# A change to a kernel

A Trainium2 kernel in Tile. Each change is traced through the code before it is run; then its result is given, and at the end why.

## The reference

~~~python
import jax, jax.numpy as jnp
from jax import lax
import numpy as np
D_MODEL = 1024
BATCH = 1
SEQ = 1024
DEPTH = 1
CHUNK = 64
Q_BLOCK = 128
HEAD_DIM = 64
FOX_HEADS = 8
SB_HEADS = 8
FOX_WIDTH = FOX_HEADS * HEAD_DIM
SB_WIDTH = SB_HEADS * HEAD_DIM
MIX_WIDTH = FOX_WIDTH + SB_WIDTH
IN_SPLITS = (FOX_WIDTH, FOX_WIDTH, FOX_WIDTH, FOX_WIDTH, FOX_HEADS,
             SB_WIDTH, SB_WIDTH, SB_WIDTH, SB_WIDTH)
IN_WIDTH = 4 * FOX_WIDTH + FOX_HEADS + 4 * SB_WIDTH
DEEPNORM_ALPHA = (2.0 * DEPTH) ** 0.25
DEEPNORM_BETA = (8.0 * DEPTH) ** -0.25
LN_EPS = 1e-5
kernel_name = "hybrid_fox_stickbreaking_deepnorm_adaln"
def _layer_norm(x, gain=None, bias=None):
    xf = x.astype(jnp.float32)
    mu = jnp.mean(xf, axis=-1, keepdims=True)
    var = jnp.mean(jnp.square(xf - mu), axis=-1, keepdims=True)
    y = (xf - mu) * lax.rsqrt(var + LN_EPS)
    if gain is not None:
        y = y * gain.astype(jnp.float32) + bias.astype(jnp.float32)
    return y
def _split_columns(h):
    outs, off = [], 0
    for w in IN_SPLITS:
        outs.append(h[..., off:off + w])
        off += w
    return outs
def _to_heads(t, n_heads):
    b, s, _ = t.shape
    return t.reshape(b, s, n_heads, HEAD_DIM).transpose(0, 2, 1, 3)
def _from_heads(t):
    b, h, s, d = t.shape
    return t.transpose(0, 2, 1, 3).reshape(b, s, h * d)
def _fox_block(q, k, v, f_q, f_k, q_pos, k_pos):
    scale = HEAD_DIM ** -0.5
    s = jnp.einsum('bhqd,bhkd->bhqk', q, k).astype(jnp.float32) * scale
    s = s + (f_q[..., :, None] - f_k[..., None, :])
    causal = k_pos[None, :] <= q_pos[:, None]
    s = jnp.where(causal, s, -jnp.inf)
    p = jax.nn.softmax(s, axis=-1)
    return jnp.einsum('bhqk,bhkd->bhqd', p.astype(v.dtype), v)
def _stick_breaking_block(q, k, v, q_pos, k_pos):
    scale = HEAD_DIM ** -0.5
    z = jnp.einsum('bhqd,bhkd->bhqk', q, k).astype(jnp.float32) * scale
    strict = k_pos[None, :] < q_pos[:, None]
    log_beta = jax.nn.log_sigmoid(z)
    log_keep = jnp.where(strict, jax.nn.log_sigmoid(-z), 0.0)
    later = lax.cumsum(log_keep, axis=3, reverse=True) - log_keep
    w = jnp.where(strict, jnp.exp(log_beta + later), 0.0)
    return jnp.einsum('bhqk,bhkd->bhqd', w.astype(v.dtype), v)
def setup_inputs(seed: int = 0) -> dict:
    key = jax.random.key(seed)
    ks = jax.random.split(key, 16)
    x = jax.random.normal(ks[0], (BATCH, SEQ, D_MODEL), jnp.float32)
    c = jax.random.normal(ks[1], (BATCH, D_MODEL), jnp.float32)
    w_ada = jax.random.normal(ks[2], (DEPTH, D_MODEL, 3 * D_MODEL), jnp.float32) * (0.5 * D_MODEL ** -0.5)
    b_ada = 0.02 * jax.random.normal(ks[3], (DEPTH, 3 * D_MODEL), jnp.float32)
    col_scale = []
    for idx, w in enumerate(IN_SPLITS):
        is_value = idx in (2, 6)
        col_scale.append(jnp.full((w,), DEEPNORM_BETA if is_value else 1.0, jnp.float32))
    col_scale = jnp.concatenate(col_scale)
    w_in = jax.random.normal(ks[4], (DEPTH, D_MODEL, IN_WIDTH), jnp.float32) * (D_MODEL ** -0.5) * col_scale
    b_f = 2.0 + 0.5 * jax.random.normal(ks[5], (DEPTH, FOX_HEADS), jnp.float32)
    w_out = jax.random.normal(ks[6], (DEPTH, MIX_WIDTH, D_MODEL), jnp.float32) * (MIX_WIDTH ** -0.5) * DEEPNORM_BETA
    ln_g = 1.0 + 0.02 * jax.random.normal(ks[7], (DEPTH, D_MODEL), jnp.float32)
    ln_b = 0.02 * jax.random.normal(ks[8], (DEPTH, D_MODEL), jnp.float32)
    return {"x": x, "c": c, "w_ada": w_ada, "b_ada": b_ada, "w_in": w_in, "b_f": b_f,
            "w_out": w_out, "ln_g": ln_g, "ln_b": ln_b}
def reference(x, c, w_ada, b_ada, w_in, b_f, w_out, ln_g, ln_b):
    dtype = x.dtype
    seq = x.shape[1]
    n_blocks = seq // Q_BLOCK
    pos = jnp.arange(seq, dtype=jnp.int32)
    for layer in range(DEPTH):
        mod = jax.nn.silu(c) @ w_ada[layer] + b_ada[layer]
        shift = mod[:, :D_MODEL]
        scale = mod[:, D_MODEL:2 * D_MODEL]
        gate = mod[:, 2 * D_MODEL:]
        u = (_layer_norm(x) * (1.0 + scale[:, None, :].astype(jnp.float32))
             + shift[:, None, :].astype(jnp.float32)).astype(dtype)
        h = u @ w_in[layer]
        fq, fk, fv, fg, ff, sq, sk, sv, sg = _split_columns(h)
        log_f = jax.nn.log_sigmoid(ff.astype(jnp.float32) + b_f[layer].astype(jnp.float32))
        f_cum = jnp.cumsum(log_f, axis=1).transpose(0, 2, 1)
        fq, fk, fv = _to_heads(fq, FOX_HEADS), _to_heads(fk, FOX_HEADS), _to_heads(fv, FOX_HEADS)
        sq, sk, sv = _to_heads(sq, SB_HEADS), _to_heads(sk, SB_HEADS), _to_heads(sv, SB_HEADS)
        fox_out, sb_out = [], []
        for i in range(n_blocks):
            qs, ke = i * Q_BLOCK, (i + 1) * Q_BLOCK
            q_pos, k_pos = pos[qs:ke], pos[:ke]
            fox_out.append(_fox_block(fq[:, :, qs:ke], fk[:, :, :ke], fv[:, :, :ke],
                                      f_cum[:, :, qs:ke], f_cum[:, :, :ke], q_pos, k_pos))
            sb_out.append(_stick_breaking_block(sq[:, :, qs:ke], sk[:, :, :ke], sv[:, :, :ke],
                                                q_pos, k_pos))
        y_fox = _from_heads(jnp.concatenate(fox_out, axis=2)) * jax.nn.silu(fg)
        y_sb = _from_heads(jnp.concatenate(sb_out, axis=2)) * jax.nn.silu(sg)
        y = jnp.concatenate([y_fox, y_sb], axis=-1) @ w_out[layer]
        resid = DEEPNORM_ALPHA * x.astype(jnp.float32) + gate[:, None, :].astype(jnp.float32) * y.astype(jnp.float32)
        x = _layer_norm(resid, ln_g[layer], ln_b[layer]).astype(dtype)
    return x
_drawn_inputs = setup_inputs
def setup_inputs(seed=0):
    import zlib
    import numpy as np
    out = dict(_drawn_inputs(seed))
    spreads = {}
    factors = {'b_ada': 8.0, 'b_f': 64.0, 'ln_g': 8.19, 'ln_b': 8.56}
    for name, (base, spread) in spreads.items():
        noise = np.random.default_rng([zlib.crc32(name.encode()), seed]).standard_normal(out[name].shape)
        drawn = base * np.exp(spread * noise) if base else spread * noise
        out[name] = __import__('jax').numpy.asarray(drawn.astype(out[name].dtype))
    for name, factor in factors.items():
        out[name] = (out[name] * factor).astype(out[name].dtype)
    return out
~~~

## The kernel

This version passes the check below. Parts that the changes do not touch are left out, as marked.

~~~python
from contextlib import ExitStack
import concourse.bass as bass
import concourse.tile as tile
from concourse import mybir
from concourse.masks import make_identity
from concourse._compat import with_exitstack
F32 = mybir.dt.float32
F32R = mybir.dt.float32r
AF = mybir.ActivationFunctionType
ALU = mybir.AluOpType
P = 128
SEQ = 1024
D = 1024
NB = 8
NPAIR = 8
# ... lines 16 to 22 left out
def tile_hybrid_layer(
# ... lines 24 to 35 left out
    w_out: bass.AP,
# ... lines 37 to 39 left out
):
    nc = tc.nc
    cp = ctx.enter_context(tc.tile_pool(name="const", bufs=1))
    sb = ctx.enter_context(tc.tile_pool(name="sb", bufs=1))
    ps = ctx.enter_context(tc.tile_pool(name="ps", bufs=1, space=bass.MemoryType.PSUM))
    dr = ctx.enter_context(tc.tile_pool(name="dr", bufs=1, space=bass.MemoryType.DRAM))
    def big(tag, bufs, name, dt=F32, shape=None):
        return sb.tile(shape or [P, 1024], dt, tag=tag, bufs=bufs, name=name)
    def att_tile(name, dt=F32):
        return big("att", 6, name, dt)
    def pt_tile(which, name, dt=F32R, shape=None):
        return big("pth" if which == 0 else "ptl", 3, name, dt, shape)
    def acc_tile(name):
        return ps.tile([P, 512], F32, tag="acc", bufs=2, name=name)
    def pv_tile(name, other=False):
        return ps.tile([P, 512], F32, tag="fl" if other else "pv", bufs=1, name=name)
    def t_tile(name):
        return ps.tile([P, 512], F32, tag="T", bufs=2, name=name)
    def s_tile(name):
        return ps.tile([P, 2, 512], F32, tag="S", bufs=1, name=name)
    RING = 5
# ... lines 61 to 68 stand in the diff
        stack = ExitStack()
        for i in instructions:
            stack.enter_context(tc.issue_after(i.ins))
        return stack
    ident = cp.tile([P, P], F32, tag="ident", name="ident")
    make_identity(nc, ident)
    causal = cp.tile([P, P], F32, tag="causal", name="causal")
    nc.gpsimd.memset(causal, 0.0)
    nc.gpsimd.affine_select(out=causal, in_=causal, pattern=[[-1, P]], base=0,
                            channel_multiplier=1, compare_op=ALU.is_ge, fill=MASKED)
    ones = cp.tile([P, 1], F32, tag="ones", name="ones")
    nc.gpsimd.memset(ones, 1.0)
    half = cp.tile([P, 1], F32R, tag="half", name="half")
    nc.gpsimd.memset(half.bitcast(F32), 0.5)
    qz = [[cp.tile([P, P], F32R, tag=f"qz{h}{b}", name=f"qz{h}{b}") for b in range(2)] for h in range(2)]
# ... lines 84 to 98 stand in the diff
    def ring_w(key):
        return [sb.tile([P, 528], F32R, tag=tag, bufs=RING, name=f"{tag}_{key}") for tag in ("whi", "wlo")]
    def fetch_w(key, src, n, scale=None, home=None):
        raw = raw_tile(f"raw_{key}")[:, :n]
        nc.sync.dma_start(raw, src)
        if scale is not None:
            nc.gpsimd.tensor_tensor(raw, raw, scale, op=ALU.mult)
        hi, lo = home or ring_w(key)
        nc.gpsimd.tensor_scalar(hi[:, :n], raw, 1.0, 1.0, op0=ALU.mult, op1=ALU.mult)
        nc.gpsimd.tensor_tensor(lo[:, :n], raw, hi.bitcast(F32)[:, :n], op=ALU.subtract)
        return hi, lo
    def fetch_half(p, m, h):
        return fetch_w(f"{p}_{m}_{h}", w_qkg[p, m, h], 512)
# ... lines 112 to 116 left out
    c_sb = cp.tile([P, NB], F32, tag="c_sb", name="c_sb")
    nc.scalar.dma_start(c_sb, c_t)
    xt, wss_sb = [], []
    def load_x(t):
        xi = att_tile(f"x_{t}") if t < 6 else pt_tile(0, f"x_{t}", F32)
        nc.sync.dma_start(xi, x[t * P:(t + 1) * P, :])
        xt.append(xi)
    def load_ss(kb):
        t = sb.tile([P, 2, D], F32, tag="v", bufs=3, name=f"wss_{kb}")
        for a in ((0, 1), (1, 2)):
            nc.sync.dma_start(t[:, a[0]:a[1], :], w_ss[kb, :, a[0]:a[1], :])
        wss_sb.append(t)
    bss_sb = cp.tile([P, NB, 2], F32, tag="bss", name="bss_sb")
    sc = cp.tile([P, NB], F32, tag="sc", name="sc")
    nc.scalar.activation(sc, c_sb, AF.Sigmoid)
    nc.gpsimd.tensor_tensor(sc, sc, c_sb, op=ALU.mult)
# ... lines 133 to 137 left out
    def ln_finish(st, name, with_eps=False):
        mv = sb.tile([P, 2], F32, tag="mv", bufs=3, name=f"mv_{name}")
        joined["last"] = nc.vector.bn_aggr(mv, st)
        rs = sb.tile([P, 2], F32, tag="rs", bufs=3, name=f"rs_{name}")
# ... lines 142 to 161 left out
    def norm_x(t, a=0, b=D):
        mv, rs = norm[t]
        xs = xt[t][:, a:b]
        if t in NORM_ON:
            return NORM_ON[t].tensor_scalar(xs, xs, mv[:, 0:1], rs[:, 0:1], op0=ALU.subtract, op1=ALU.mult)
        return nc.scalar.activation(xs, xs, AF.Identity, scale=rs[:, 0:1], bias=rs[:, 1:2])
    def mod_term(kb, i):
        w = wss_sb[kb][:, i, :].rearrange("p (a b) -> p a b", a=2)
        return nc.vector.tensor_tensor_reduce(out=w, in0=sc_all, in1=w, op0=ALU.mult, op1=ALU.add, scale=1.0,
                                              scalar=bss_sb[:, kb, i:i + 1], accum_out=modc[:, kb, i:i + 1])
    xT = {}
    def u_turn(kb, a=0, b=512, tp=None, tiles=None):
        tp = xT[kb, a] = tp or t_tile(f"xT_{kb}_{a}")
        for t in tiles or range(a // P, b // P):
            nc.tensor.transpose(tp[:, t * P - a:t * P - a + P], xt[t][:, kb * P:(kb + 1) * P], ident)
    def u_high(kb, a=0, b=512):
        return nc.scalar.activation(u_hi[kb][:, a:b], xT[kb, a][:, :b - a], AF.Identity,
                                    scale=modc[:, kb, 0:1], bias=modc[:, kb, 1:2])
    def u_full(kb, a=0, b=512):
        full = xT[kb, a][:, :b - a]
        return nc.scalar.activation(full, full, AF.Identity, scale=modc[:, kb, 0:1], bias=modc[:, kb, 1:2])
# ... lines 183 to 185 left out
    def u_rest(kb, a=0, b=512):
        return nc.vector.tensor_tensor(u_lo[kb][:, a:b], xT.pop((kb, a))[:, :b - a],
                                       u_hi[kb].bitcast(F32)[:, a:b], op=ALU.subtract)
    def evac_q(p, ch, acc, qst, heads):
        s = slice(ch * 512, ch * 512 + 512)
        for h in heads:
            r = slice(h * HD, h * HD + HD)
            o = slice((1 - h) * HD, (1 - h) * HD + HD)
            nc.scalar.activation(qst[h][r, s], acc[r, :], AF.Copy, scale=SCALE)
            nc.vector.scalar_tensor_tensor(qst[h][o, s], acc[r, :], SCALE, qst[h].bitcast(F32)[r, s],
                                           op0=ALU.mult, op1=ALU.subtract)
    def evac_k(p, ch, acc, kst, klo, heads):
        s = slice(ch * 512, ch * 512 + 512)
        for h in heads:
            r = slice(h * HD, h * HD + HD)
            o = slice((1 - h) * HD, (1 - h) * HD + HD)
            first = nc.scalar.copy(kst[h][r, s], acc[r, :])
            kf = kst[h].bitcast(F32)
            nc.sync.dma_start(kf[o, s], kf[r, s])
            if p not in CASTS_FIRST:
                last = nc.vector.tensor_tensor(klo[r, s], acc[r, :], kf[r, s], op=ALU.subtract)
        if p in CASTS_FIRST:
            for h in heads:
                r = slice(h * HD, h * HD + HD)
                last = nc.vector.tensor_tensor(klo[r, s], acc[r, :], kst[h].bitcast(F32)[r, s], op=ALU.subtract)
# ... lines 211 to 218 stand in the diff
        s = slice(ch * 512, ch * 512 + 512)
        nc.tensor.matmul(acc, hi[:, c], u_hi[kt][:, s], start=(kt == 0), stop=False)
        nc.tensor.matmul(acc, hi[:, c], u_lo[kt][:, s], start=False, stop=False)
        nc.tensor.matmul(acc, lo[:, c], u_hi[kt][:, s], start=False, stop=(kt == NB - 1))
    qst, kst, klo, sgt, vt = {}, {}, {}, {}, {}
    def make_q(p):
        qst[p] = [big("q", 4, f"q_{p}_{h}", F32R) for h in range(2)]
    def make_k(p):
        kst[p] = [big("k", 4, f"k_{p}_{h}", F32R) for h in range(2)]
        klo[p] = big("kl", 2, f"kl_{p}", F32R)
    def make_g(p):
        sgt[p] = big("sg", 2, f"sg_{p}")
    def evac_m(p, m, ch, acc, heads=(0, 1)):
        if m == 0:
            evac_q(p, ch, acc, qst[p], heads)
        elif m == 1:
            return evac_k(p, ch, acc, kst[p], klo[p], heads)
        else:
            evac_g(p, ch, acc, sgt[p])
    def gen_m(p, m):
        tiles = fetch_m(p, m)
        yield
        (make_q, make_k, make_g)[m](p)
        for ch in ((1, 0) if m == 2 and p >= 4 else (0, 1)):
            acc = acc_tile(f"m_{p}_{m}_{ch}")
            for kt in range(NB):
                m_step(acc, tiles, kt, ch)
                if kt == NB - 1:
                    evac_m(p, m, ch, acc)
                if kt % 2 == 1:
                    yield
    fsb = cp.tile([P, 8, NB], F32, tag="fsb", name="fsb")
    flf = cp.tile([P, 1 + 8 * NB], F32, tag="flf", name="flf")
    nc.gpsimd.memset(flf[:, 0:1], 0.0)
    later = cp.tile([P, 8, NB], F32, tag="later", name="later")
    nc.gpsimd.memset(later, 1.0)
    nc.gpsimd.memset(later[:, :, 0:1], 0.0)
    def make_v(g):
        for p in (2 * g, 2 * g + 1):
            vt[p] = sb.tile([P, NB, 256], F32R, tag="v", bufs=3, name=f"v_{p}")
    v_last = []
    def v_tile(g, t, acc, quarters):
        n = 264 if g == 1 else 256
        ts_ = slice(t * P, (t + 1) * P)
        for kt in range(NB):
            hi, lo = quarters[kt // 2]
            s = slice((kt % 2) * n, (kt % 2) * n + n)
            nc.tensor.matmul(acc[:, :n], u_hi[kt][:, ts_], hi[:, s], start=(kt == 0), stop=False)
            nc.tensor.matmul(acc[:, :n], u_lo[kt][:, ts_], hi[:, s], start=False, stop=False)
# ... lines 268 to 279 left out
    def gen_v(g, quarters=None, tiles=range(NB)):
        n = 264 if g == 1 else 256
        if quarters is None:
            quarters = []
            for h in range(4):
                src = w_vf[h] if g == 1 else w_v[g - (g > 1), h]
# ... lines 286 to 389 left out
    def att_transpose(u):
# ... lines 391 to 393 left out
        for g in range((i // 4) + 1):
# ... lines 395 to 398 left out
            hi, lo = st_pt[p, h, j, g]
# ... lines 400 to 403 left out
            t3 = tp[:, :n * P].rearrange("p (a b) -> p a b", a=n)
# ... lines 405 to 408 left out
        acc = pv_tile(f"pv_{p}_{h}_{j}")
# ... lines 410 to 432 left out
    def chain(gens):
        for g in gens:
            yield from g
    def beside(main, side):
        for x_ in main:
            next(side, None)
            yield
        for _ in side:
            pass
    START = ((0, 0), (0, 1), (0, 2), (1, 0), (1, 1))
    NW = 4
    xt_early = t_tile("xT_early")
    acc0 = [t_tile("st_q0"), acc_tile("st_k0"), acc_tile("st_g0"), pv_tile("st_q1"), pv_tile("st_k1", True)]
    raw_w, split, split_at, used = {}, {}, {}, [0]
# ... lines 447 to 453 left out
    def load_w4(kb, n=1):
        raw = start_raw(n).rearrange("p (m c) -> p m c", m=NW)
        src = w_qkg.rearrange("p m h k c -> (p m) h k c")[0:NW, kb // 4, :, kb % 4 * P:(kb % 4 + n) * P]
# ... lines 457 to 459 left out
    def load_w1(h):
        raw = start_raw(1)
        nc.sync.dma_start(raw, w_qkg[START[NW][0], START[NW][1], h])
        raw_w["h", h] = raw.rearrange("p (m c) -> p m c", m=4)
    def start_split(key):
        n = len(split)
        if n < RING:
            hi, lo = ring_w(f"st{n}")
        else:
            home = (pt_tile(1, f"hw_{n}") if n < RING + 3 else pt_tile(0, f"hw_{n}") if n == RING + 3
                    else big("sg", 2, f"hw_{n}", F32R))
            hi, lo = home[:, :512], home[:, 512:]
        split[key] = hi, lo
# ... lines 473 to 477 left out
    def start_steps(ns, accs, kb, a=0, b=512, parts=(0, 1)):
        s = slice(a, b)
        w = {}
        for n in ns:
            hi, lo = split[("k", kb) if n < NW else ("h", kb // 4)]
            at = n if n < NW else kb % 4
# ... lines 484 to 488 left out
        if 1 in parts:
            for n in ns:
                nc.tensor.matmul(accs[n], w[n][0], u_lo[kb][:, s], start=False, stop=(kb == NB - 1))
    def busy(n):
        for _ in range(n):
# ... lines 494 to 528 left out
    with after(rounded):
        norm_x(3, FIRST, D)
    start_split(("k", 1))
    load_ss(4)
    load_w4(4, 2)
    for p in range(2):
        make_q(p)
        make_k(p)
# ... lines 537 to 544 stand in the diff
            v0_home.update({m: (home[:, 2 * m], home[:, 2 * m + 1]) for m in range(2)})
        v0_raw[n] = start_raw(1)
        nc.sync.dma_start(v0_raw[n], w_v[0, n])
    def v0_split(n):
        hi, lo = v0_w[n] = v0_home[n]
        nc.scalar.copy(hi, v0_raw[n])
        nc.gpsimd.tensor_tensor(lo, v0_raw[n], hi.bitcast(F32), op=ALU.subtract)
    for kb in range(NB):
# ... lines 553 to 559 left out
        start_steps(ALL[:4], acc0, kb, parts=(0,))
        u_turn(kb + 1, tp=xt_early if kb else acc0[NW])
        with after(split_at["k", kb + 1][0]):
            high = u_high(kb + 1)
        if kb == 0:
            with after(high):
                start_split(("h", 0))
            high = split_at["h", 0][0]
        with after(high):
# ... lines 569 to 575 left out
        if kb == 0:
            start_steps(ALL[:4], acc0, kb, parts=(1,))
        else:
            if kb == 1:
                start_steps(ALL[4:], acc0, 0)
            start_steps(ALL[4:], acc0, kb, parts=(0,))
            start_steps(ALL, acc0, kb, parts=(1,))
# ... lines 583 to 614 left out
    def gate_term(kt, h):
        s = slice(h * 512, h * 512 + 512)
        if kt == 0:
            nc.gpsimd.tensor_scalar(gate[:, s], wg[kt][:, s], sc[:, 0:1], 1.0, op0=ALU.mult, op1=ALU.mult)
        else:
            nc.gpsimd.tensor_scalar(wg[kt][:, s], wg[kt][:, s], sc[:, kt:kt + 1], 1.0, op0=ALU.mult, op1=ALU.mult)
            nc.gpsimd.tensor_tensor(gate[:, s], gate[:, s], wg[kt][:, s], op=ALU.add)
    def gen_gate():
        parts = [pt_tile(0, f"gate_{x}") for x in range(2)]
        nc.scalar.copy(parts[0], gate)
        nc.gpsimd.tensor_tensor(parts[1], gate, parts[0].bitcast(F32), op=ALU.subtract)
        for _ in range(GATE):
            yield
        for h in range(2):
            s = slice(h * 512, h * 512 + 512)
            gp = t_tile(f"gate_{h}")
            for part in range(2):
                nc.tensor.matmul(gp, half.to_broadcast([P, P]), parts[part][:, s], start=(part == 0), stop=(part == 1))
            nc.vector.scalar_tensor_tensor(gate[:, s], bg[:, s], 0.5, gp, op0=ALU.mult, op1=ALU.add)
            yield
# ... lines 635 to 639 left out
    def v_first(t, acc):
        for _ in v_tile(0, t, acc, v0_w):
            pass
    v_first(0, late_acc[:, 0, :])
    with after(*v_last):
        for t in (5, 6, 7):
            norm_x(t)
    v_first(1, t_tile("v_0_1"))
    v_first(2, late_acc[:, 1, :])
# ... lines 649 to 654 stand in the diff
        if kb + 2 < NB:
            rounded = late_round(kb + 2)
        start_steps(range(2), acc1, kb, 512, 1024)
        if kb < 4:
            load_gate(kb)
            gate_term(kb, 0)
            gate_term(kb, 1)
        if kb == 3:
# ... lines 663 to 668 left out
            nc.sync.dma_start(bg, b_gate.to_broadcast([P, D]))
# ... lines 670 to 674 left out
    for n in range(5):
# ... lines 676 to 679 left out
        if n == 2:
            floor.append(ps.tile([P, 512], F32, tag="fl", bufs=1, name="floor"))
            nc.vector.memset(floor[0][:, :512 - P], 0.0)
            nc.scalar.copy(floor[0][:, 512 - P:], ident)
    bf_sb = cp.tile([P, 8], F32, tag="bf", name="bf_sb")
# ... lines 685 to 688 left out
    def gen_forget():
        logs = forget_logs()
        for _ in range(FROW):
            yield
        yield from forget_rows(logs)
    wop = {}
    def load_op(name, jp, tags):
        o = OPS.index(name)
        pair = []
        for x_ in range(2):
            tag = tags[x_]
            t = big(tag, {"q": 4, "k": 4, "pth": 3, "ptl": 3}.get(tag, 1), f"w{name}_{jp}_{x_}", F32R)
            nc.sync.dma_start(t.bitcast(F32), wo_dr[o, x_, jp])
            pair.append(t)
        wop[name, jp] = pair
    def w_of(name, j, a=0, b=512):
        at = j % 2 * 512
        return (t[:, at + a:at + b] for t in wop[name, j // 2])
    LOW, HIGH = slice(0, 512), slice(512, 1024)
    def take(key, src):
# ... lines 709 to 799 stand in the diff
        nc.sync.dma_start(lgb[0][0], ln_g.to_broadcast([P, D]))
        nc.sync.dma_start(lgb[0][1], ln_b.to_broadcast([P, D]))
    ps_ln = []
    def ln_to_psum():
        both = s_tile("ps_gain")
        ps_ln.append([both[:, c, :] for c in range(2)])
        ps_ln.append([t_tile(f"ps_bias_{c}") for c in range(2)])
        for i in range(2):
# ... lines 808 to 855 stand in the diff
        acc = acc[:, :b - a]
        nc.tensor.matmul(acc, yh, hi, start=j == 0, stop=False)
        nc.tensor.matmul(acc, yl, hi, start=False, stop=False)
        nc.tensor.matmul(acc, yh, lo, start=False, stop=j == 3)
    lower, upper, c1, u2 = {}, {}, {}, []
    def load_rows(t):
        lower[t] = big("k" if t < 2 else "q", 4, f"r_{4 + t}")
        nc.sync.dma_start(lower[t], x[(4 + t) * P:(5 + t) * P, :])
# ... lines 864 to 871 stand in the diff
            stats[t] = sb.tile([P, 3, 6], F32, tag="st", bufs=3, name=f"st_b{t}")[:, :n, :]
        nc.vector.bn_stats(stats[t][:, h, :], r[:, s])
    def lower_done(t):
        r, row = lower[t], 4 + t
        def small(name):
            return sb.tile([P, 2], F32, tag="rs", bufs=3, name=f"{name}_{row}")
        sums, rs, squares = small("sums"), small("rs"), [pv_tile(f"sq_{x_}_{row}", x_) for x_ in range(2)]
        mv = sb.tile([P, 2], F32, tag="mv", bufs=3, name=f"mv_{row}")
        nc.scalar.activation(r, r, AF.Identity, accum_out=sums[:, 0:1])
        nc.gpsimd.tensor_scalar(mv[:, 0:1], sums[:, 0:1], -1.0 / D, 1.0, op0=ALU.mult, op1=ALU.mult)
        for x_, s in enumerate((LOW, HIGH)):
            nc.scalar.activation(squares[x_], r[:, s], AF.Square, bias=mv[:, 0:1],
                                 accum_out=(sums[:, 1:2], mv[:, 1:2])[x_])
        nc.gpsimd.tensor_tensor(rs[:, 0:1], sums[:, 1:2], mv[:, 1:2], op=ALU.add)
        nc.gpsimd.tensor_scalar(rs[:, 0:1], rs[:, 0:1], 1.0 / D, EPS, op0=ALU.mult, op1=ALU.add)
        nc.gpsimd.tensor_tensor(rs[:, 0:1], rs[:, 0:1], mhalf, op=ALU.pow)
        nc.gpsimd.tensor_tensor(rs[:, 1:2], mv[:, 0:1], rs[:, 0:1], op=ALU.mult)
        nc.scalar.activation(r, r, AF.Identity, scale=rs[:, 0:1], bias=rs[:, 1:2])
    def lower_out(t):
        r, row = lower[t], 4 + t
        for s in (LOW, HIGH):
            nc.gpsimd.tensor_tensor(r[:, s], r[:, s], lgb[0][0][:, s], op=ALU.mult)
            nc.vector.tensor_tensor(r[:, s], r[:, s], lgb[0][1][:, s], op=ALU.add)
        nc.sync.dma_start(out[row * P:(row + 1) * P, :], r)
    def upper_start(t):
        for s, part in ((LOW, c1[t // 2][:, t % 2 * 512:][:, :512]), (HIGH, u2[t // 2][:, t % 2])):
            nc.vector.scalar_tensor_tensor(upper[t][:, s], upper[t][:, s], ALPHA, part,
                                           op0=ALU.mult, op1=ALU.add)
    def upper_done(t):
        r = upper[t]
        final = t == 0
        mv, rs = ln_finish(stats[t], f"b{t}", with_eps=final)
        for a, b in ((0, 512), (512, 832)) if final else ((0, 512), (512, 1024)):
            gain, bias = (ps_ln[i][a // 512][:, :b - a] for i in range(2))
            nc.vector.scalar_tensor_tensor(r[:, a:b], r[:, a:b], mv[:, 0:1], gain,
                                           op0=ALU.subtract, op1=ALU.mult)
            nc.vector.scalar_tensor_tensor(r[:, a:b], r[:, a:b], rs[:, 0:1], bias,
                                           op0=ALU.mult, op1=ALU.add)
            nc.sync.dma_start(out[t * P:(t + 1) * P, a:b], r[:, a:b])
        if final:
            e = slice(832, 1024)
            nc.gpsimd.tensor_scalar(rs[:, 1:2], mv[:, 0:1], rs[:, 0:1], -1.0, op0=ALU.mult, op1=ALU.mult)
            nc.scalar.activation(r[:, e], r[:, e], AF.Identity, scale=rs[:, 0:1], bias=rs[:, 1:2])
            nc.gpsimd.tensor_tensor(r[:, e], r[:, e], lgb[0][0][:, e], op=ALU.mult)
            nc.vector.tensor_tensor(r[:, e], r[:, e], ps_ln[1][1][:, 832 - 512:], op=ALU.add)
            nc.sync.dma_start(out[t * P:(t + 1) * P, e], r[:, e])
    def gen_first_half():
        for p0 in (0, 2):
            ts = (p0, p0 + 1)
            accs = {t: acc_tile(f"p1_{t}") for t in ts}
            for jp in range(2):
                for t in ts:
                    for j in (2 * jp, 2 * jp + 1):
                        block_step(accs[t], "A11", "B11", t, j)
                        yield
# ... lines 927 to 933 stand in the diff
                    y_big("A22", jp)
            for t in ts:
                acc = acc_tile(f"p7_{t}")
                for j in range(4):
                    block_step(acc, "S3", "T3", t, j)
# ... lines 939 to 945 stand in the diff
    def product(acc, yname, wname, t):
        for j in range(4):
            block_step(acc, yname, wname, t, j)
            yield
    def gen_second_half():
        u2[:] = [pt_tile(x_, f"u2_{x_}", F32, [P, 2, 512]) for x_ in range(2)]
        for p0 in (0, 2):
            ts = (p0, p0 + 1)
            for t in ts:
                acc = acc_tile(f"p6_{t}")
                yield from product(acc, "S2", "T2", t)
                nc.vector.tensor_tensor(u2[t // 2][:, t % 2], c1[t // 2][:, t % 2 * 512:][:, :512], acc, op=ALU.add)
                for s in (LOW, HIGH):
                    add_to(lower[t], s, u2[t // 2][:, t % 2])
            if p0 == 2:
                for jp in range(2):
                    load_op("B22", jp, (("u6", "v6"), ("u7", "v7"))[jp])
                for j in range(3):
                    y_ring("S4", j)
            for t in ts:
                acc = acc_tile(f"p4_{t}")
                yield from product(acc, "A22", "T4", t)
                add_to(lower[t], LOW, acc)
# ... lines 969 to 976 stand in the diff
                    upper_start(3 - t)
                    lower_out(t - 2)
        ln_to_psum()
    def gen_last():
        for t in range(3, -1, -1):
            final = t == 0
# ... lines 983 to 985 left out
            for j in range(4):
                block_step(acc, "A12", "B21", t, j)
                yield
            add_to(upper[t], LOW, acc)
            groups = ((0, 256), (256, 512)) if final else ((0, 512),)
            row_stats(upper[t], t, 0, LOW, 1 + len(groups))
            if final:
                nc.gpsimd.tensor_scalar_add(stats[t][:, 0, 2:3], stats[t][:, 0, 2:3], EPS * D)
            for g, (a, b) in enumerate(groups):
                acc = acc_tile(f"p3_{t}_{a}")
                for j in range(4):
# ... lines 997 to 1003 stand in the diff
        tiles = fetch_m(p, 2)
        yield
        make_g(p)
        accs = [acc_tile(f"m_{p}_2_{ch}") for ch in range(2)]
        for kt in range(NB):
            for ch in (1, 0):
                m_step(accs[ch], tiles, kt, ch)
            if kt == NB - 1:
                for ch in (1, 0):
                    evac_m(p, 2, ch, accs[ch])
            name, jp = (("B11", 0), ("B11", 1), ("T3", 0), ("T3", 1), ("S3", 0), ("S3", 1), ("T2", 0), ("T2", 1))[kt]
            (y_two if name == "S3" else load_op)(name, jp, (f"u{kt}", f"v{kt}"))
            yield
    fillers = chain([
        beside(chain([gen_v(0, v0_w, range(4, NB)), gen_m(1, 2)]), gen_gate()),
        gen_m(2, 0), gen_m(2, 1), gen_v(1),
        beside(chain([gen_m(2, 2), gen_m(3, 0), gen_m(3, 1), gen_m(3, 2)]), gen_forget()),
        beside(chain([gen_m(4, 0), gen_m(4, 1), gen_v(2),
# ... lines 1022 to 1028 stand in the diff
    LEAD = 2
    LAG = 2
    W0 = 100.0
# ... lines 1032 to 1045 stand in the diff
        if p < NPAIR - 1:
            return [(p, h, i) for h in range(2) for i in reversed(range(NB))]
        return [(p, h, i + d) for i in reversed(range(0, NB, 2)) for h in range(2) for d in (1, 0)]
    units = [u for p in range(NPAIR) for u in order(p)]
    want = [0.0]
    for p in range(NPAIR):
        size = [W0 + u[2] + 1 for u in order(p)]
        if p == NPAIR - 1:
            size = [1] * G7 + [0] * (16 - G7)
        for w in size:
            for _ in range(2):
                want.append(want[-1] + FILL[p] * w / (2 * sum(size)))
# ... lines 1058 to 1064 stand in the diff
            if k == 16 * 4 - 1:
                load_fb(0)
                load_fb(1)
            if k == 0:
                att_query(units[0])
            with after(*last_evac if k == 0 else ()):
                att_scores(units[k], units[k + 1] if k + 1 < len(units) else None)
            if k == 16 * 4 - 1:
                ps_causal.append(ps.tile([P, 512], F32, tag="fl", bufs=1, name="ps_causal"))
                nc.scalar.copy(ps_causal[0][:, :P], causal)
# ... lines 1075 to 1077 left out
            if 4 <= p < NPAIR - 1 and i == 0:
                load_fb(2 * (p - 4) + h + 2)
        fill(want[2 * k + LEAD + 1])
        while ready:
            att_pv(*ready.pop(0))
        if LAG <= k < len(units) + LAG:
            u = units[k - LAG]
            att_transpose(u)
            seen.add(u)
            if (u[0], u[1], u[2] ^ 1) in seen:
                ready.append((u[0], u[1], u[2] // 2))
        fill(want[2 * k + LEAD + 2])
        if k >= LAST + OUT0:
            for _ in range(TAIL[min(k - LAST - OUT0, len(TAIL) - 1)]):
# ... lines 1092 to 1109 stand in the diff
_OUTS = [((1024, 1024), 'float32')]
def _layout(i):
    import numpy as np
    w_ada, b_ada, w_in, w_out = (np.asarray(i[k])[0] for k in ('w_ada', 'b_ada', 'w_in', 'w_out'))
    a = {}
    a['x'] = np.asarray(i['x'])[0]
# ... lines 1116 to 1134 left out
    a['w_out'] = np.concatenate([w_out[512:], w_out[:512]], 0)
# ... lines 1136 to 1138 left out
def kernel(**inputs):
# ... lines 1140 to 1142 left out
    from concourse import mybir as _mybir
    from concourse.bass_utils import run_bass_kernel_spmd as _run
    nc = _bacc.Bacc("TRN2", target_bir_lowering=False, num_devices=1, dynamic_dma_scratch_size=2048)
    arrays, args = {}, []
    for name, v in _layout(inputs).items():
        a = _np.ascontiguousarray(v)
        arrays[f"in_{name}_dram"] = a
        args.append(nc.dram_tensor(f"in_{name}_dram", a.shape, _mybir.dt.from_np(a.dtype), kind="ExternalInput").ap())
    for i, (shape, dtype) in enumerate(_OUTS):
        dt = _mybir.dt.from_np(_np.dtype(dtype))
        args.append(nc.dram_tensor(f"out_{i}_dram", shape, dt, kind="ExternalOutput").ap())
# ... lines 1154 to 1157 left out
~~~

## The check

Each version is built for the chip and then run in the instruction-level simulator with its race detector on. The run must end, and the outputs must be finite and agree with the reference within bounds. A version can fail by a data race, a semaphore race, a deadlock, NaN or inf, wrong values, a read of memory that it has not written, or a refusal by the build. The simulator fills memory that was never written with NaN and refuses most reads of bytes that still belong to an earlier tile. Tile gives a tile its slot at its first write; tiles of one tag take their slots in the order in which the code first writes them, while other ready work may be reordered; a deadlock over slots is found when the kernel is built.

## Change 1, to the kernel above

~~~diff
--- before.py
+++ after.py
@@ -61,8 +61,7 @@
     WARM = (1, 1, 0, 0, 0)
     NORM_ON = {6: nc.vector, 7: nc.vector}
     FROW = 12
-    SPACE = 3
-    YSPACE = 2
+    SPACE = 2
     GATE = 3
     CASTS_FIRST = (2, 7)
     def after(*instructions):
@@ -84,15 +83,13 @@
     for h in range(2):
         for t in qz[h]:
             nc.gpsimd.memset(t.bitcast(F32), 0.0)
-    gate = cp.tile([P, D], F32, tag="gate", name="gate")
     mhalf = cp.tile([P, 1], F32, tag="mhalf", name="mhalf")
     nc.gpsimd.memset(mhalf, -0.5)
     y_dr = dr.tile([NPAIR, P, SEQ], F32, tag="y_dr", name="y_dr")
     OPS = ("B11", "T3", "T2", "T4", "T1", "B21", "B22")
     wo_dr = dr.tile([len(OPS), 2, 2, P, D], F32, tag="wo_dr", name="wo_dr")
-    YOPS = ("A11", "S3", "S2", "A22", "S1", "A12", "S4")
-    yo_dr = dr.tile([len(YOPS), 2, P, 2, 2, 512], F32, tag="yo_dr", name="yo_dr")
-    s_dr = dr.tile([4, P, 512], F32, tag="s_dr", name="s_dr")
+    b_dr = {n: dr.tile([4, P, 512], F32, tag=f"b_{n}", name=f"b_{n}") for n in ("B11", "B22", "T1", "T3", "T2", "T4")}
+    s_dr = {n: dr.tile([4, P, 512], F32, tag=f"s_{n}", name=f"s_{n}") for n in ("S1", "S2", "S3", "S4")}
     f_dr = dr.tile([8, SEQ], F32, tag="f_dr", name="f_dr")
     def raw_tile(name):
         return sb.tile([P, 528], F32, tag="wraw", bufs=3, name=name)
@@ -211,8 +208,9 @@
         return first, last
     def evac_g(p, ch, acc, sg):
         s = slice(ch * 512, ch * 512 + 512)
-        nc.scalar.activation(sg[:, s], acc, AF.Tanh, scale=0.5)
-        nc.vector.scalar_tensor_tensor(sg[:, s], sg[:, s], 1.0, acc, op0=ALU.add, op1=ALU.mult)
+        sign = 1.0 if ch else -1.0
+        nc.scalar.activation(sg[:, s], acc, AF.Tanh, scale=0.5 * sign)
+        nc.vector.scalar_tensor_tensor(sg[:, s], sg[:, s], sign, acc, op0=ALU.add, op1=ALU.mult)
     def m_step(acc, tiles, kt, ch):
         hi, lo = tiles[kt // 4]
         c = slice((kt % 4) * P, (kt % 4) * P + P)
@@ -537,8 +535,9 @@
     ALL = range(NW + 1)
     v0_w, v0_raw = {}, {}
     spare = big("sg", 2, "v0_w2", F32R)
+    home3 = big("gate", 1, "v0_w3", F32R)
     v0_home = {2: (spare[:, :512], spare[:, 512:]),
-               3: [sb.tile([P, 528], F32R, tag="wraw", bufs=3, name=f"v0_w3_{x}")[:, :512] for x in range(2)]}
+               3: [home3[:, x * 512:x * 512 + 512] for x in range(2)]}
     def v0_load(n):
         if n == 0:
             home = sb.tile([P, 4, 512], F32R, tag="v", bufs=3, name="v0_home")
@@ -649,6 +648,7 @@
     late_round(0)
     rounded = late_round(1)
     v_first(3, acc_tile("v_0_3"))
+    gate = big("gate", 1, "gate")
     acc1 = [late_acc[:, 0, :], late_acc[:, 1, :]]
     evacs = [(2, 0), (3, 0), (3, 1), (4, 0), (4, 1)]
     for kb in range(NB):
@@ -709,91 +709,92 @@
         raw = raw_tile(f"raw_{key}")[:, :512]
         nc.sync.dma_start(raw, src)
         return raw
-    def less(out, a, b):
-        nc.vector.tensor_tensor(out, a, b, op=ALU.subtract)
-        return out
-    def cast(hi, lo, raw, engine=None):
-        nc.scalar.copy(hi, raw)
-        (engine or nc.gpsimd).tensor_tensor(lo, raw, hi.bitcast(F32), op=ALU.subtract)
+    def add_in(out, src):
+        nc.gpsimd.dma_start(out, src, accum_op=ALU.add, max_dma_last_dim=2048)
+    def copied(out, src):
+        nc.sync.dma_start(out, src)
+    def cast(hi, lo, raw, high=None):
+        if high is nc.gpsimd:
+            nc.gpsimd.tensor_scalar(hi, raw, 1.0, 1.0, op0=ALU.mult, op1=ALU.mult)
+        else:
+            nc.scalar.copy(hi, raw)
+        nc.gpsimd.tensor_tensor(lo, raw, hi.bitcast(F32), op=ALU.subtract)
+    def pause(n):
+        for _ in range(n):
+            yield
+    def send(where, pair):
+        for x_, t in enumerate(pair):
+            nc.sync.dma_start(where[x_], t.bitcast(F32))
     def gen_split_out():
-        def fetch(pr, h, key):
-            s = slice(h * 512, h * 512 + 512)
-            raw = take(f"o{key}", w_out[pr * P:(pr + 1) * P, s])
-            nc.gpsimd.tensor_tensor(raw, raw, gate[:, s], op=ALU.mult)
-            return raw
-        def store(name, j, raw):
+        state = {}
+        def load(key, src):
+            state["next"] = take(f"o{key}", src)
+        def flush():
+            for where, what in state.pop("out", ()):
+                nc.sync.dma_start(where, what)
+        def split(name, j, raw, high):
             hi, lo = (t[:, :512] for t in ring_w(f"o{name}{j}"))
-            cast(hi, lo, raw)
+            cast(hi, lo, raw, high)
             at = slice(j % 2 * 512, j % 2 * 512 + 512)
-            for x_, t in enumerate((hi, lo)):
-                nc.sync.dma_start(wo_dr[OPS.index(name), x_, j // 2, :, at], t.bitcast(F32))
-        def pause(n=SPACE):
-            for _ in range(n):
-                yield
-        for j in range(4):
-            cur = fetch(j, 0, f"a{j}")
-            store("B11", j, cur)
-            yield from pause()
-            new = fetch(j, 1, f"b{j}")
-            cur = less(new, new, cur)
-            store("T1", j, cur)
-            yield from pause()
-            new = fetch(4 + j, 1, f"c{j}")
-            store("B22", j, new)
-            cur = less(new, new, cur)
-            yield from pause()
-            store("T2", j, cur)
-            yield from pause()
-            new = fetch(j, 0, f"d{j}")
-            store("T3", j, less(new, cur, new))
-            yield from pause()
-            new = fetch(4 + j, 0, f"e{j}")
-            store("B21", j, new)
-            new = less(new, new, cur)
-            yield from pause()
-            store("T4", j, new)
-            yield from pause()
-    def y_stage(name, j, raw, engine=None):
-        hi, lo = (t[:, :512] for t in ring_w(f"y{name}{j}"))
-        cast(hi, lo, raw, engine or nc.vector)
-        for x_, t in enumerate((hi, lo)):
-            nc.sync.dma_start(yo_dr[YOPS.index(name), j // 2, :, j % 2, x_], t.bitcast(F32))
-    def gen_y_first():
-        for j in range(4):
-            a = take(f"A11{j}", y_dr[j, :, LOW])
-            y_stage("A11", j, a)
-            for _ in range(YSPACE):
-                yield
-            b = take(f"A21{j}", y_dr[j, :, HIGH])
-            less(b, a, b)
-            nc.sync.dma_start(s_dr[j], b)
-            y_stage("S3", j, b)
-            for _ in range(YSPACE):
-                yield
-    def until(steps):
-        while done[0] < steps:
-            yield
-    def gen_y_pair(j, space):
-        a = take(f"A22{j}", y_dr[4 + j, :, HIGH])
-        y_stage("A22", j, a)
-        yield
-        b = take(f"A21{j}", y_dr[j, :, HIGH])
-        nc.vector.tensor_tensor(b, a, b, op=ALU.add)
-        y_stage("S1", j, b)
-        for _ in range(space):
-            yield
-        b = take(f"S3{j}", s_dr[j])
-        less(b, a, b)
-        y_stage("S2", j, b)
-        for _ in range(space):
-            yield
-        a = take(f"A12{j}", y_dr[4 + j, :, LOW])
-        y_stage("A12", j, a)
-        yield
-        less(b, a, b)
-        y_stage("S4", j, b)
-        for _ in range(space):
-            yield
+            return [(wo_dr[OPS.index(name), x_, j // 2, :, at], t.bitcast(F32)) for x_, t in enumerate((hi, lo))]
+        jobs = []
+        for k in range(2):
+            for j in range(4):
+                for name, h in ((("B11", 0), ("B12", 1)), (("B21", 0), ("B22", 1)))[k]:
+                    jobs.append((name, j, w_out[(4 * k + j) * P:(4 * k + j + 1) * P, HIGH if h else LOW], h))
+            jobs.append(None)
+        keep = {"B11": ("B11",), "B12": ("T1", "T3"), "B21": ("T4",), "B22": ("B22", "T2")}
+        order_ = [j for j in jobs if j]
+        load(order_[0][0] + str(order_[0][1]), order_[0][2])
+        for n, (name, j, src, h) in enumerate(order_):
+            yield from pause(SPACE)
+            flush()
+            raw = state.pop("next")
+            if n + 1 < len(order_):
+                load(order_[n + 1][0] + str(order_[n + 1][1]), order_[n + 1][2])
+            if n in (0, 8):
+                flip = gate[:, HIGH] if n == 0 else gate
+                nc.gpsimd.tensor_scalar(flip, flip, -1.0, 1.0, op0=ALU.mult, op1=ALU.mult)
+            nc.gpsimd.tensor_tensor(raw, raw, gate[:, HIGH if h else LOW], op=ALU.mult)
+            out = [(b_dr[d][j], raw) for d in keep[name]]
+            if name != "B12":
+                out += split(name, j, raw, BHIGH)
+            state["out"] = out
+            if n == 9:
+                add_in(b_dr["T1"], b_dr["B11"])
+        yield from pause(SPACE)
+        flush()
+        yield from pause(SPACE)
+        add_in(b_dr["T3"], b_dr["B22"])
+        add_in(b_dr["T2"], b_dr["T1"])
+        yield from pause(SPACE)
+        order_ = [(name, j) for name in STAGED for j in range(4)]
+        load("T30", b_dr["T3"][0])
+        for n, (name, j) in enumerate(order_):
+            yield from pause(SPACE)
+            flush()
+            raw = state.pop("next")
+            if n + 1 < len(order_):
+                load("%s%d" % order_[n + 1], b_dr[order_[n + 1][0]][order_[n + 1][1]])
+            state["out"] = split(name, j, raw, None)
+            if n == 2:
+                add_in(b_dr["T4"], b_dr["T2"])
+        yield from pause(SPACE)
+        flush()
+    def sums_first():
+        copied(s_dr["S1"], y_dr[0:4, :, HIGH])
+        copied(s_dr["S3"], y_dr[0:4, :, HIGH])
+    def sums_third():
+        add_in(s_dr["S3"], y_dr[0:4, :, LOW])
+    def sums_copy():
+        copied(s_dr["S2"], s_dr["S3"])
+    def sums_low(a, b):
+        for n in ("S1", "S2"):
+            add_in(s_dr[n][a:b], y_dr[4 + a:4 + b, :, HIGH])
+    def sums_last(a, b):
+        copied(s_dr["S4"][a:b], s_dr["S2"][a:b])
+    def sums_high(a, b):
+        add_in(s_dr["S4"][a:b], y_dr[4 + a:4 + b, :, LOW])
     lgb = {}
     def load_ln():
         lgb[0] = [att_tile(f"ln_{x_}") for x_ in "gb"]
@@ -808,48 +809,25 @@
             for c in range(2):
                 nc.scalar.copy(ps_ln[i][c], lgb[0][i][:, c * 512:c * 512 + 512])
     yop = {}
+    SOURCE = {"A11": lambda j: y_dr[j, :, LOW], "A22": lambda j: y_dr[4 + j, :, HIGH],
+              "A12": lambda j: y_dr[4 + j, :, LOW]}
+    def y_src(name, j):
+        return SOURCE[name](j) if name in SOURCE else s_dr[name][j]
+    def y_split(name, j, pair):
+        hi, lo = yop[name, j, "t"] = pair
+        nc.sync.dma_start(lo.bitcast(F32), y_src(name, j))
+        cast(hi, lo, lo.bitcast(F32))
     def y_big(name, jp):
-        t = yop[name, jp] = sb.tile([P, 2, 2, 512], F32R, tag="v", bufs=3, name=f"y{name}_{jp}")
-        nc.sync.dma_start(t.bitcast(F32), yo_dr[YOPS.index(name), jp])
+        t = sb.tile([P, 2, 2, 512], F32R, tag="v", bufs=3, name=f"y{name}_{jp}")
         for d in range(2):
-            yop[name, 2 * jp + d, "t"] = [t[:, d, x_, :] for x_ in range(2)]
-    def y_two(name, jp, tags, parts=2):
-        o = YOPS.index(name)
-        pair = []
-        for x_, tag in enumerate(tags):
-            t = big(tag, 4 if tag in "qk" else 1, f"y{name}_{jp}_{x_}", F32R)
-            t3 = t.rearrange("p (a b) -> p a b", a=2)
-            nc.sync.dma_start(t3.bitcast(F32)[:, :parts], yo_dr[o, jp, :, :parts, x_])
-            pair.append(t3)
+            y_split(name, 2 * jp + d, [t[:, d, x_, :] for x_ in range(2)])
+    def y_two(name, jp, tags):
+        pair = [big(tag, 4 if tag in "qk" else 1, f"y{name}_{jp}_{x_}", F32R).rearrange("p (a b) -> p a b", a=2)
+                for x_, tag in enumerate(tags)]
         for d in range(2):
-            yop[name, 2 * jp + d, "t"] = [t[:, d] for t in pair]
-    def y_ring(name, j, load=True):
-        pair = yop[name, j, "t"] = [t[:, :512] for t in ring_w(f"{name}_{j}")]
-        if load:
-            for x_, t in enumerate(pair):
-                nc.sync.dma_start(t.bitcast(F32), yo_dr[YOPS.index(name), j // 2, :, j % 2, x_])
-    held = []
-    def last_pair_low():
-        a = take("A22_3", y_dr[7, :, HIGH])
-        y_stage("A22", 3, a, nc.gpsimd)
-        b = take("A21_3", y_dr[3, :, HIGH])
-        nc.gpsimd.tensor_tensor(b, a, b, op=ALU.add)
-        y_stage("S1", 3, b, nc.gpsimd)
-        b = take("S3_3", s_dr[3])
-        less(b, a, b)
-        y_ring("S2", 3, False)
-        cast(*yop["S2", 3, "t"], b)
-        held.append(b)
-    def last_pair_high(c):
-        s2 = held[0]
-        if len(held) == 1:
-            held.append(raw_tile("A12_3"))
-            y_ring("S4", 3, False)
-        a = held[1]
-        nc.sync.dma_start(a[:, c], y_dr[7, :, c])
-        cast(*(t[:, c] for t in yop["A12", 3, "t"]), a[:, c])
-        nc.gpsimd.tensor_tensor(s2[:, c], a[:, c], s2[:, c], op=ALU.subtract)
-        cast(*(t[:, c] for t in yop["S4", 3, "t"]), s2[:, c])
+            y_split(name, 2 * jp + d, [t[:, d] for t in pair])
+    def y_ring(name, j):
+        y_split(name, j, [t[:, :512] for t in ring_w(f"{name}_{j}")])
     def block_step(acc, yname, wname, t, j, a=0, b=512):
         yh, yl = (v[:, t * P:(t + 1) * P] for v in yop[yname, j, "t"])
         hi, lo = w_of(wname, j, a, b)
@@ -864,8 +842,8 @@
     def load_upper(t):
         upper[t] = att_tile(f"r_{t}")
         nc.sync.dma_start(upper[t], x[t * P:(t + 1) * P, :])
-    def add_to(r, s, acc):
-        nc.vector.tensor_tensor(r[:, s], r[:, s], acc, op=ALU.add)
+    def add_to(r, s, acc, op=ALU.add):
+        nc.vector.tensor_tensor(r[:, s], r[:, s], acc, op=op)
     stats = {}
     def row_stats(r, t, h, s, n=2):
         if h == 0:
@@ -927,7 +905,7 @@
                     if jp:
                         if t % 2 == 0:
                             c1[t // 2] = big(("sg", "kl")[t // 2], 2, f"c1_{t // 2}")
-                        nc.scalar.copy(c1[t // 2][:, t % 2 * 512:][:, :512], accs[t])
+                        nc.scalar.mul(c1[t // 2][:, t % 2 * 512:][:, :512], accs[t], -1.0)
             if p0 == 2:
                 for jp in range(2):
                     load_op("T4", jp, (("u0", "v0"), ("u1", "v1"))[jp])
@@ -939,7 +917,7 @@
                     yield
                 for s in (LOW, HIGH):
                     nc.vector.scalar_tensor_tensor(lower[t][:, s], lower[t][:, s], ALPHA, acc,
-                                                   op0=ALU.mult, op1=ALU.add)
+                                                   op0=ALU.mult, op1=ALU.subtract)
         for jp in range(2):
             load_op("T1", jp, (("u2", "v2"), ("u3", "v3"))[jp])
             y_two("S1", jp, (("u4", "v4"), ("u5", "v5"))[jp])
@@ -969,8 +947,8 @@
             for t in ts:
                 acc = acc_tile(f"p5_{t}")
                 yield from product(acc, "S1", "T1", t)
-                add_to(lower[t], HIGH, acc)
-                add_to(u2[t // 2], t % 2, acc)
+                add_to(lower[t], HIGH, acc, ALU.subtract)
+                add_to(u2[t // 2], t % 2, acc, ALU.subtract)
                 lower_done(t)
                 if p0 == 2:
                     upper_start(t)
@@ -997,7 +975,7 @@
                     block_step(acc, "S4", "B22", t, j, a=a, b=b)
                     yield
                 s = slice(512 + a, 512 + b)
-                add_to(upper[t], s, acc[:, :b - a])
+                add_to(upper[t], s, acc[:, :b - a], ALU.subtract)
                 row_stats(upper[t], t, 1 + g, s)
             upper_done(t)
     def gen_last_g(p):
@@ -1022,7 +1000,7 @@
                       gen_m(4, 2), gen_m(5, 0), gen_m(5, 1), gen_m(5, 2),
                       gen_m(6, 0), gen_m(6, 1), gen_v(3), gen_m(6, 2),
                       gen_m(7, 0), gen_m(7, 1)]),
-               chain([gen_split_out(), gen_y_first(), until(168), gen_y_pair(0, 2), until(203), gen_y_pair(1, 2)])),
+               gen_split_out()),
         gen_last_g(7),
     ])
     FILL = (18, 36, 34, 34, 36, 36, 29, 8)
@@ -1032,14 +1010,24 @@
     OUT0 = 4
     TAIL = (2, 2, 2, 2, 2, 2, 4, 4, 4, 4, 8)
     G7 = 6
-    PREP = {0: lambda: y_big("A11", 0), 3: lambda: y_big("A11", 1), 11: last_pair_low,
-            6: lambda: y_ring("S2", 0), 7: lambda: y_ring("S2", 1), 8: lambda: y_ring("S2", 2)}
-    third = gen_y_pair(2, 1)
+    LAST = 16 * (NPAIR - 1)
+    STAGED = ("T3", "T2", "T4", "T1")
+    BHIGH = nc.gpsimd
     done = [0]
     def fill(want):
         while done[0] < want:
             done[0] += 1
             next(fillers, None)
+    def last_low():
+        sums_low(3, 4)
+        y_ring("S2", 3)
+        sums_last(3, 4)
+    PREP = {16 * 4 + 6: sums_first, 16 * 4 + 9: sums_third, 16 * 4 + 13: sums_copy,
+            16 * 6 + 7: lambda: sums_low(0, 2), 16 * 6 + 9: lambda: sums_last(0, 2), 16 * 6 + 11: lambda: sums_high(0, 2),
+            LAST: lambda: y_big("A11", 0), LAST + 3: lambda: y_big("A11", 1),
+            LAST + 5: lambda: sums_low(2, 3), LAST + 7: lambda: sums_last(2, 3), LAST + 9: lambda: sums_high(2, 3),
+            LAST + 6: lambda: y_ring("S2", 0), LAST + 7: lambda: y_ring("S2", 1), LAST + 8: lambda: y_ring("S2", 2),
+            LAST + 12: last_low}
     def order(p):
         if p < 4:
             return [(p, h, i) for h in range(2) for i in range(NB)]
@@ -1058,7 +1046,6 @@
     want += [want[-1]] * 16
     seen = set()
     ready = []
-    LAST = 16 * (NPAIR - 1)
     tail = chain([gen_first_half(), gen_second_half(), gen_last()])
     for k in range(len(units) + LAG + 1):
         if k < len(units):
@@ -1092,18 +1079,17 @@
                 next(tail, None)
         if 3 <= k - LAST < 7:
             load_rows(k - LAST - 3)
-        if 2 <= k - LAST < 9:
-            next(third, None)
-        if k - LAST in PREP:
-            PREP[k - LAST]()
+        if k in PREP:
+            PREP[k]()
     load_ln()
     for jp in range(2):
         load_op("B21", jp, ("pth", "ptl"))
-        y_two("A12", jp, ("qk"[jp],) * 2, 2 - jp)
     for t in range(4):
         load_upper(t)
-    last_pair_high(slice(256, 512))
-    last_pair_high(slice(0, 256))
+    sums_high(3, 4)
+    y_ring("S4", 3)
+    for jp in range(2):
+        y_two("A12", jp, ("qk"[jp],) * 2)
     for _ in tail:
         pass
     pe_order.__exit__(None, None, None)
~~~

### Trace

1. The hunks, in order.
 - SPACE goes from 3 to 2 and YSPACE is removed.
 - `gate` leaves the const pool. yo_dr goes; six `b_dr` tiles and four `s_dr` tiles come in DRAM.
 - `evac_g` gains `sign` (-1 for ch 0, +1 for ch 1).
 - `v0_home[3]` moves from two "wraw" slots to `home3`, tag "gate", bufs 1. `gate` becomes the second tile of that tag, after `v_first(3, ...)`.
 - `gen_split_out` and the y staging are rewritten around accumulating DMAs (`add_in`) and DRAM copies.
 - The y loaders now load raw rows and split on chip.
 - `add_to` gains `op`. Signs change for c1, S3·T3, S1·T1 and S4·B22.
 - Fillers drop the y generators. `PREP` is keyed by absolute k, and the final loads are reordered.

2. Space. `gate` and `home3` share one [P, 1024] slot of 4 KiB; the const copy of the same size is gone. SBUF does not grow, and the new staging is in DRAM. This closes.

3. Slot of tag "gate". `home3` is written by `v0_split(3)`. It is read through `quarters[kt // 2]` for kt 6 and 7 in `v_first(0..3)`, which the code writes before `gate_term(0, 0)`, the first write of `gate`. Can this lock? `gate` gets its slot only after `v_first(3, ...)`. The matmuls of tiles 0 to 3 read u_hi, u_lo, v0_w and a PSUM accumulator; none of the printed operands comes from `gate`. The gate matmuls in `gen_gate` do depend on it and are traced later than those tiles.
 A cycle would need a read of `home3` to wait behind `gate`. `pe_order` is closed at the end, but the line that opens it is left out. The one ordering helper printed, `after`, only places instructions behind given ones. So the slot delays the gate work; a cycle is not shown.

4. Signs of y. For ch 0, `AF.Tanh` with scale -0.5 gives -t, and (-t - 1)·acc = -(t + 1)·acc. For ch 1 the value is unchanged. The slice s is over sequence, so the LOW half of `y_dr` is negated: A11' = -A11 and A12' = -A12, while A21 and A22 stay positive.

5. The sums. `sums_first` copies A21 into S1 and S3. `sums_third` adds LOW, so S3' = A21 - A11 = -S3. `sums_copy` then copies it to S2, and `sums_low` adds A22: S1 = A21 + A22 and S2 = A21 + A22 - A11, both as before. S4' = S2 + A12' = S2 - A12 = -S4.
 Order in k: 70, 73, 77, then 103, 105, 107 for pairs 4 and 5, then 117, 119, 121 for pair 6, and `last_low` at 124. Every `s_dr` row is written before the next sum on it, and the dependencies are tracked per tile. The Trainium skill's DMA page warns that an accumulate beside another access loses data unless the earlier semaphore is awaited; Tile generates that wait. `accum_op` is issued from gpsimd, as that page requires. This closes.

6. Signs of the weights. `order_` has B11 and B12 alternating at n 0 to 7, and B21 and B22 alternating at n 8 to 15. At n = 0 the flip is `gate[:, HIGH]`, so B11 is +B11 (LOW untouched) and B12' = -B12. At n = 8 the flip is the whole `gate`: LOW becomes negative and HIGH positive again. So B21' = -B21 and B22 = +B22.

7. `b_dr`. T1 starts as -B12, and T3 likewise; T4 starts as -B21; T2 starts as B22.
 - `add_in(b_dr["T1"], b_dr["B11"])` at n = 9 gives B11 - B12 = -T1. B11 rows were all flushed by then: row 3 is n = 6, flushed at n = 7, and B12 row 3 at n = 8.
 - T3 = B22 - B12, unchanged from before.
 - T2 = B22 + B11 - B12 = B22 - T1, unchanged.
 - `add_in(b_dr["T4"], b_dr["T2"])` at staged n = 2 gives T4' = T2 - B21.
 The last flush (n = 15) comes before the T3 and T2 adds. `STAGED` order T3, T2, T4, T1 reads T4 first at n = 7, when it is loaded for n = 8, after the add. No unwritten read arises.

8. What was T4 before? In the removed code `cur = less(new, new, cur)` made cur = B22 - T1 = T2. T3 was stored through `less(new, cur, new)`, which leaves cur as T2. Then `new = less(new, new, cur)` on the fetched B21 gave T4 = B21 - T2. The new staged T4' is therefore the negative of the old T4.

9. Product by product, against the consumers.
 - A11'·B11 = -A11·B11; `nc.scalar.mul(..., -1.0)` restores c1.
 - S3'·T3 is negative; `op1=ALU.subtract` restores it.
 - S2·T2 is unchanged and added.
 - S1·T1' is negative; both `add_to` calls have `ALU.subtract`.
 - S4'·B22 is negative; `add_to(upper[t], s, ..., ALU.subtract)` restores it.
 - A12'·B21' has two negations and is added in `gen_last`. This is right.
 - A22·T4' is negative. Its consumer, in `gen_second_half`, is the unchanged line `add_to(lower[t], LOW, acc)`, with op left at `ALU.add`. Is the sign restored elsewhere?

10. Follow the last item. A22 is `y_dr[4 + j, :, HIGH]`, positive by step 4; `y_split` and `cast` keep the sign; `load_op("T4", ...)` reads what `split` stored, with no sign. The lower LOW quarter should be A21·B11 + A22·B21 = u2 + S3·T3 + A22·(B21 - T2). The new code forms u2 + S3·T3 + A22·(T2 - B21), wrong by 2·A22·(T2 - B21). T2 is a sum of three blocks, so the error is as large as the product itself. It enters rows 512 to 1023, columns 0 to 511, and then the norm statistics of the whole of those rows. `lower_done(t)` comes later and cannot undo it. All values stay finite.

11. Remaining places. `y_split` loads raw fp32 into `lo`, casts to `hi`, then writes lo = lo - hi in place, elementwise on gpsimd with SBUF operands: legal. `y_ring("S4", 3)` follows `sums_high(3, 4)`, and S4 rows 0 to 2 have been summed by `y_ring("S4", j)`. `flip` on gpsimd follows `gen_gate`, which precedes the `gen_split_out` filler. `add_to(lower, s, u2)` has no sign to change.

12. Weighing. The missing subtract on A22·T4 is certain on every schedule that runs to the end, and the outputs are finite. The "gate" slot shared with `home3` is the only candidate for an earlier stop, and it rests on an ordering line that is not printed. The forecast is wrong values in rows 512 to 1023.

Verdict before the run: it gives wrong values (chance of passing: 4 in 100).

### Result

The version produced NaN or inf.

~~~text
NonfiniteError: s_S4_101 has 65536 nan elements, 100%
~~~

## Trying a fix

The message names one DRAM block of `s_S4`, 128 by 512 = 65536 elements, all NaN. `PREP` writes the key `LAST + 7` twice. A Python dict keeps the later value, `y_ring("S2", 1)`, so `sums_last(2, 3)` never runs, contrary to step 5 of the trace. At `LAST + 9`, `sums_high(2, 3)` therefore accumulates onto `s_dr["S4"][2:3]`, which nothing wrote. A repair can give the copy its own key after `sums_low(2, 3)` and before `sums_high(2, 3)`. Keys 9 and 10 are free once the latter moves by one, and the `y_ring` calls stay put. No other key repeats. Independently, the fault of steps 9 and 10 remains: `A22` times the negated `T4` is added, so its `add_to` needs `ALU.subtract`.

~~~diff
--- before.py
+++ after.py
@@ -944,5 +944,5 @@
                 acc = acc_tile(f"p4_{t}")
                 yield from product(acc, "A22", "T4", t)
-                add_to(lower[t], LOW, acc)
+                add_to(lower[t], LOW, acc, ALU.subtract)
             for t in ts:
                 acc = acc_tile(f"p5_{t}")
@@ -1026,5 +1026,5 @@
             16 * 6 + 7: lambda: sums_low(0, 2), 16 * 6 + 9: lambda: sums_last(0, 2), 16 * 6 + 11: lambda: sums_high(0, 2),
             LAST: lambda: y_big("A11", 0), LAST + 3: lambda: y_big("A11", 1),
-            LAST + 5: lambda: sums_low(2, 3), LAST + 7: lambda: sums_last(2, 3), LAST + 9: lambda: sums_high(2, 3),
+            LAST + 5: lambda: sums_low(2, 3), LAST + 9: lambda: sums_last(2, 3), LAST + 10: lambda: sums_high(2, 3),
             LAST + 6: lambda: y_ring("S2", 0), LAST + 7: lambda: y_ring("S2", 1), LAST + 8: lambda: y_ring("S2", 2),
             LAST + 12: last_low}
~~~

All four S4 rows are now copied from S2 before `A12` is added, and row 2 is complete at k = 122, before the tail writes `y_ring("S4", j)` at k = 130. The subtract restores A22·(B21 - T2), the last unmatched sign. No tile is added, so space is unchanged. The residual risk is a fault that the NaN hid, such as an ordering of the last DMAs resting on lines left out. Chance of passing: 88 in 100.

The patched version passed the check.

The run confirms that the build and the simulated values pass with both hunks in; the patched version was not run on a chip. The patch cures the fault: keys 121 and 122 now hold the copy and the accumulate, and no calls collide. It gives up only their earlier places, 119 and 121. `last_low` could be a model for joining such calls under one key. Neither hunk was tested alone, so the sign hunk is supported by arithmetic, not by its own run.

## Why change 1 failed

Two rules decide the case. The first comes from the code's language: a dict literal that repeats a key keeps only the last value, silently. Before the change the keys of `PREP` were 0, 3, 11, 6, 7 and 8, all different, and `y_stage("S4", j, b)` stored finished rows, so no row needed a base for an accumulate.

The second is arithmetic: a product with one negated factor has to be subtracted, or negated before it is added, as `nc.scalar.mul(..., -1.0)` does for `c1`. Before the change no factor was negated.

On a chip (not run) the DMA would add to whatever row 2 held, since the Trainium skill's DMA page says an accumulate reads its destination, and `block_step(acc, "S4", "B22", ...)` would consume it: harm.

The trace in hindsight. Step 5 went wrong. It lists "117, 119, 121 for pair 6" and concludes "Every `s_dr` row is written before the next sum on it". It assumed that each printed entry of `PREP` runs, without writing out the keys. Evaluated, the keys from `LAST` on are 112, 115, 117, 119, 121, 118, 119, 120 and 124. The only lookup, `PREP[k]()`, calls one function per k.

Step 11 repeats the error: "S4 rows 0 to 2 have been summed" is false for row 2, which had no base. Step 12's "only candidate for an earlier stop" falls with it. So do step 10's "All values stay finite" and step 12's "the outputs are finite". Step 5's "S4' = S2 + A12'" fails for row 2 as well. Step 12's forecast of wrong values in rows 512 to 1023 missed the other half: the S4·B22 product is applied to `upper`, which is rows 0 to 511.

The sign fault of steps 9 and 10 is real by the arithmetic. The patched version removes it with `add_to(lower[t], LOW, acc, ALU.subtract)`. Alone it would have given finite wrong values, and the NaN was met first. The slot concern in step 3 produced no stop: the failing version got as far as simulation, and the patched version, with the same shared slot, passed.

To carry over. When a change schedules work through a dict literal with computed keys, evaluate every key and look for repeats, then confirm that each accumulating DMA's destination still has an initial write that is actually traced.
